# Part of block 0's 31-tap depthwise convolution moved to TensorE, later cache-tail writes, and an overlapped epilogue for the last two blocks

A Trainium2 kernel in raw Bass for eight cores, reviewed for correctness before it was run.

## The reference

~~~python
import jax, jax.numpy as jnp
from jax import lax
import numpy as np
D_MODEL = 1024
BATCH = 16
SEQ = 4096
DEPTH = 1
DEC_BATCH = 32
DEC_SEQ = 64
PAST_LEN = 4096
CHUNK = 64
D_MIX = D_MODEL
D_A = D_MIX // 2
D_B = D_MIX - D_A
D_IN = 2 * D_A + 3 * D_B
CONV_A_WIDTH = 31
CONV_B_WIDTH = 3
D_FF = -(-8 * D_MODEL // (3 * 256)) * 256
EPS = 1e-6
kernel_name = "hybrid_conformer_shortconv_stream_step"
def rms_norm(x, g):
    x32 = x.astype(jnp.float32)
    y = x32 * lax.rsqrt(jnp.mean(x32 * x32, axis=-1, keepdims=True) + EPS)
    return (y * g.astype(jnp.float32)).astype(x.dtype)
def layer_norm(x, g, b):
    x32 = x.astype(jnp.float32)
    mu = jnp.mean(x32, axis=-1, keepdims=True)
    xc = x32 - mu
    y = xc * lax.rsqrt(jnp.mean(xc * xc, axis=-1, keepdims=True) + EPS)
    return (y * g.astype(jnp.float32) + b.astype(jnp.float32)).astype(x.dtype)
def causal_dwconv(u, hist, w):
    k = w.shape[0]
    up = jnp.concatenate([hist.astype(u.dtype), u], axis=1)
    y = lax.conv_general_dilated(
        up, w[:, None, :].astype(u.dtype), window_strides=(1,), padding="VALID",
        dimension_numbers=("NWC", "WIO", "NWC"), feature_group_count=u.shape[-1])
    return y, up[:, up.shape[1] - (k - 1):, :]
def mixer(h, hist_a, hist_b, w_in, conv_a_w, conv_a_b, ln_g, ln_b, conv_b_w, w_out):
    p = jnp.einsum("btd,de->bte", h, w_in)
    a_val, a_gate, g_b, g_c, v = jnp.split(
        p, [D_A, 2 * D_A, 2 * D_A + D_B, 2 * D_A + 2 * D_B], axis=-1)
    a = a_val * jax.nn.sigmoid(a_gate)
    a, new_a = causal_dwconv(a, hist_a, conv_a_w)
    a = jax.nn.silu(layer_norm(a + conv_a_b, ln_g, ln_b))
    u, new_b = causal_dwconv(g_c * v, hist_b, conv_b_w)
    bo = g_b * u
    out = jnp.einsum("bte,ed->btd", jnp.concatenate([a, bo], axis=-1), w_out)
    return out, new_a, new_b
def swiglu(h, w_gate_up, w_down):
    gu = jnp.einsum("btd,df->btf", h, w_gate_up)
    g, u = jnp.split(gu, 2, axis=-1)
    return jnp.einsum("btf,fd->btd", jax.nn.silu(g) * u, w_down)
def setup_inputs(seed: int = 0) -> dict:
    key = jax.random.key(seed)
    ks = jax.random.split(key, 20)
    n = jax.random.normal
    f32 = jnp.float32
    return {
        "x_prompt": n(ks[0], (BATCH, SEQ, D_MODEL), f32),
        "x_sample": n(ks[1], (DEC_BATCH, DEC_SEQ, D_MODEL), f32),
        "cache_conv_a": 0.5 * n(ks[2], (DEPTH, DEC_BATCH, CONV_A_WIDTH - 1, D_A), f32),
        "cache_conv_b": 0.5 * n(ks[3], (DEPTH, DEC_BATCH, CONV_B_WIDTH - 1, D_B), f32),
        "norm_mix_pre": 1.0 + 0.01 * n(ks[4], (DEPTH, D_MODEL), f32),
        "norm_mix_post": 1.0 + 0.01 * n(ks[5], (DEPTH, D_MODEL), f32),
        "w_in": n(ks[6], (DEPTH, D_MODEL, D_IN), f32) * D_MODEL ** -0.5,
        "conv_a_w": n(ks[7], (DEPTH, CONV_A_WIDTH, D_A), f32) * CONV_A_WIDTH ** -0.5,
        "conv_a_b": 0.01 * n(ks[8], (DEPTH, D_A), f32),
        "conv_a_ln_g": 1.0 + 0.01 * n(ks[9], (DEPTH, D_A), f32),
        "conv_a_ln_b": 0.01 * n(ks[10], (DEPTH, D_A), f32),
        "conv_b_w": n(ks[11], (DEPTH, CONV_B_WIDTH, D_B), f32) * CONV_B_WIDTH ** -0.5,
        "w_out": n(ks[12], (DEPTH, D_MIX, D_MODEL), f32) * D_MIX ** -0.5,
        "norm_ffn_pre": 1.0 + 0.01 * n(ks[13], (DEPTH, D_MODEL), f32),
        "norm_ffn_post": 1.0 + 0.01 * n(ks[14], (DEPTH, D_MODEL), f32),
        "w_gate_up": n(ks[15], (DEPTH, D_MODEL, 2 * D_FF), f32) * D_MODEL ** -0.5,
        "w_down": n(ks[16], (DEPTH, D_FF, D_MODEL), f32) * D_FF ** -0.5,
    }
def reference(x_prompt, x_sample, cache_conv_a, cache_conv_b, norm_mix_pre, norm_mix_post,
              w_in, conv_a_w, conv_a_b, conv_a_ln_g, conv_a_ln_b, conv_b_w, w_out,
              norm_ffn_pre, norm_ffn_post, w_gate_up, w_down):
    def run(x, hists_a, hists_b):
        new_as, new_bs = [], []
        for l in range(DEPTH):
            m, na, nb = mixer(rms_norm(x, norm_mix_pre[l]), hists_a[l], hists_b[l],
                              w_in[l], conv_a_w[l], conv_a_b[l], conv_a_ln_g[l],
                              conv_a_ln_b[l], conv_b_w[l], w_out[l])
            x = x + rms_norm(m, norm_mix_post[l])
            f = swiglu(rms_norm(x, norm_ffn_pre[l]), w_gate_up[l], w_down[l])
            x = x + rms_norm(f, norm_ffn_post[l])
            new_as.append(na)
            new_bs.append(nb)
        return x, jnp.stack(new_as), jnp.stack(new_bs)
    nb_p = x_prompt.shape[0]
    zeros_a = jnp.zeros((DEPTH, nb_p, CONV_A_WIDTH - 1, D_A), x_prompt.dtype)
    zeros_b = jnp.zeros((DEPTH, nb_p, CONV_B_WIDTH - 1, D_B), x_prompt.dtype)
    y_prompt, conv_a_prompt, conv_b_prompt = run(x_prompt, zeros_a, zeros_b)
    y_sample, conv_a_sample, conv_b_sample = run(x_sample, cache_conv_a, cache_conv_b)
    return (y_prompt, y_sample, conv_a_prompt, conv_b_prompt, conv_a_sample, conv_b_sample)
~~~

## The kernel before

This version passed the check below.

Parts that the change does not touch are left out, as marked.

~~~python
import numpy as np
import concourse.bass as bass
import concourse.mybir as mybir
from concourse.bass_utils import run_bass_kernel_spmd
F32 = mybir.dt.float32
BF16 = mybir.dt.bfloat16
AF = mybir.ActivationFunctionType
ALU = mybir.AluOpType
D = 1024
DA = 512
DB = 512
DIN = 2560
DFF = 2816
KA = 31
KB = 3
EPS = 1e-6
NDC = 8
NFC = 22
NPAR = 37
RING = 8
NTMP = 9
N_CORES = 8
E_ORDER = [0, 4, 1, 5, 2, 6, 3, 7, 12, 16, 8, 13, 17, 9, 14, 18, 10, 15, 19, 11]
class _Op:
    __slots__ = ("eng", "fn", "deps", "idx", "signal", "dma_slot", "dma_val", "waits", "sigval")
class Prog:
    ENGS = ("pe", "act", "dve", "pool", "sp")
# ... lines 28 to 103 left out
    def emit_engine(self, e, eng, esem, dsem):
        for o in self.ops[e]:
# ... lines 106 to 111 left out
            if o.dma_slot is not None:
                ins.then_inc(dsem[o.dma_slot], 16)
            elif o.signal:
                ins.then_inc(esem[e], 1)
class _Psum:
    def __init__(self):
        self.held = [False] * 8
        self.stamp = [0] * 8
        self.clock = 0
    def alloc1(self):
        free = [b for b in range(8) if not self.held[b]]
        assert free, "out of PSUM banks"
# ... lines 124 to 126 left out
    def alloc_pair(self):
# ... lines 128 to 131 left out
        return b
    def release(self, *banks):
        for b in banks:
            assert self.held[b]
# ... lines 136 to 138 left out
def build_program(NP, SEQ, NS, LS=64):
    assert SEQ % 512 == 0 and (NS * LS) % 128 == 0 and NS * (KA - 1) <= 128
    nc = bass.Bass("TRN2", target_bir_lowering=False)
    P = Prog()
    PS = _Psum()
    def din(name, shape, dt=F32):
        return nc.dram_tensor(name, list(shape), dt, kind="ExternalInput").ap()
    def dout(name, shape, dt=F32):
        return nc.dram_tensor(name, list(shape), dt, kind="ExternalOutput").ap()
# ... lines 148 to 171 left out
    ws_in = nc.dram_tensor("ws_in", [10, 128, 2048], BF16, kind="Internal").ap()
    ws_gu = nc.dram_tensor("ws_gu", [NFC, 128, 2048], BF16, kind="Internal").ap()
    ws_dn = nc.dram_tensor("ws_dn", [12, 128, 2048], BF16, kind="Internal").ap()
    from contextlib import ExitStack
    es = ExitStack()
    def sb(name, shape, dt=F32):
        return es.enter_context(nc.sbuf_tensor(name, list(shape), dt))
# ... lines 179 to 203 left out
    ps = es.enter_context(nc.psum_tensor("ps", [128, 4096], F32))
# ... lines 205 to 207 left out
    tmp_pinned = set()
    def new_tmp(pin=False):
        while True:
            i = cnt["tmp"] % NTMP
# ... lines 212 to 244 left out
    ST_IN = [("act", 0), ("act", 1), ("h", 0), ("h", 1)]
# ... lines 246 to 248 left out
    gpool = {"ap": [("act", 0), ("act", 1)], "pos": 0}
    def set_pool(ap):
        gpool["ap"] = ap
        gpool["pos"] = 0
# ... lines 253 to 255 left out
    stored = set()
    def cast_stage(rs):
        for item in list(pending):
            if rs is None or any(r in rs for r in item[0]):
# ... lines 260 to 368 left out
    IN_COLS = [0, 512, 256, 768, 1536, 2048, 1024, 1792, 2304, 1280]
# ... lines 370 to 384 left out
    P.op("dve", lambda e: e.memset(eps_t[:], EPS), writes=["eps_t"])
    def load_gb():
        for i, g in enumerate((g_post1, g_post2)):
            P.op("act", lambda e, i=i, g=g: e.dma_start(out=gb_t[i][:], in_=g[0, :].partition_broadcast(128)),
# ... lines 389 to 442 left out
    def make_blocks():
# ... lines 444 to 458 left out
        for k0 in range(0, NS, spb):
# ... lines 460 to 466 left out
            b.xrows = [xs[k0 * LS + t * 128:k0 * LS + (t + 1) * 128, :] for t in range(b.TT)]
            b.yrows = [ys[k0 * LS + t * 128:k0 * LS + (t + 1) * 128, :] for t in range(b.TT)]
            blks.append(b)
        for i, b in enumerate(blks):
# ... lines 471 to 476 left out
        blks[1].mh = [(mixH[:, c, :], ("mixH", c)) for c in range(4)]
        last = blks[-1]
        last.h, last.hr = x_t[1 - last.buf], ("x", 1 - last.buf)
        return blks
    blocks = make_blocks()
# ... lines 482 to 488 left out
    def load_x(b, q="act"):
        for tt in range(b.TT):
            P.op(q, lambda e, tt=tt: e.dma_start(out=x_t[b.buf][:, tt, :], in_=b.xrows[tt]),
                 writes=[("x", b.buf, tt)], dma_slot=("x", q, b.buf, tt))
    def phase_hist(b):
        if not b.first:
            return
        if b.kind == "p":
            for c in range(4):
                P.op("pool", lambda e, c=c: e.memset(aview(a_ext, c, b, 0, KA - 1, KA - 1), 0.0), writes=[("ahist", c)])
                P.op("pool", lambda e, c=c: e.memset(aview(cv_ext, c, b, 0, KB - 1, KB - 1), 0.0), writes=[("bhist", c)])
            return
        s0, ns = b.seqs[0], b.nseg
        for (cache, K1, buf, hname) in ((cache_a, KA - 1, a_ext, "ahist"), (cache_b, KB - 1, cv_ext, "bhist")):
            stg, stg_r = b.cst[hname]
            rows = ns * K1
            tb1 = PS.alloc1()
            def _tr(e, stg=stg, rows=rows, tb1=tb1):
                ins = None
                for c in range(4):
                    ins = e.transpose(out=bank(tb1)[:, c * 128:c * 128 + rows], in_=stg[0:rows, c * 128:(c + 1) * 128],
                                      identity=ident_f[0:rows, 0:rows])
                return ins
            P.op("pe", _tr, reads=[stg_r, "ident_f"], writes=[("ps", tb1)])
            tmp_pinned.discard(stg_r[1])
            gain = 2.0 if hname == "ahist" else 1.0
            for c in range(4):
                P.op("dve", lambda e, c=c, tb1=tb1, rows=rows, K1=K1, buf=buf, gain=gain: e.tensor_scalar(
                    out=aview(buf, c, b, 0, K1, K1),
                    in0=bank(tb1)[:, c * 128:c * 128 + rows].rearrange("p (s k) -> p s k", k=K1),
                    scalar1=gain, scalar2=None, op0=ALU.mult),
                    reads=[("ps", tb1)], writes=[(hname, c)])
            PS.release(tb1)
    def load_cache(b):
        if b.kind == "p":
            return
        s0, ns = b.seqs[0], b.nseg
        b.cst = {}
        for (cache, K1, hname) in ((cache_a, KA - 1, "ahist"), (cache_b, KB - 1, "bhist")):
            stg, stg_r = new_tmp(pin=True)
            b.cst[hname] = (stg, stg_r)
# ... lines 530 to 532 left out
    def phase0_sq(b):
        ss4, ss4_r = new_st4()
        for tt in range(b.TT):
            P.op("act", lambda e, tt=tt: e.activation(out=xn_t[tt], in_=x_t[b.buf][:, tt, :], func=AF.Square,
                                                      scale=1.0 / 32.0, accum_out=ss4[:, tt:tt + 1]),
                 reads=[("x", b.buf, tt)], writes=[ss4_r, ("xn", tt)])
        b.r4 = rstd(ss4, ss4_r, b.TT)
    def phase0_scale(b):
        r4, r4_r = b.r4
        for tt in range(b.TT):
            P.op("act", lambda e, tt=tt: e.activation(out=xn_t[tt], in_=x_t[b.buf][:, tt, :], func=AF.Copy,
                                                      scale=r4[:, tt:tt + 1]),
                 reads=[("x", b.buf, tt), r4_r], writes=[("xn", tt)])
    def phase0_tr(b):
        for tt in range(b.TT):
            norm_tr(xn_t[tt], ("xn", tt), b.xT, b.xTr, tt)
    def win_mm(b, piece, q):
        N = b.TT * 128
        bk = PS.alloc1()
        slot, srs = piece
        wv = slot.rearrange("p (dc e) -> p dc e", dc=NDC)
        def _mm(e):
            ins = None
            for dc in range(NDC):
                ins = e.matmul(out=bank(bk, N), lhsT=wv[:, dc, q * 128:(q + 1) * 128], rhs=b.xT[:, dc, 0:N],
                               start=(dc == 0), stop=(dc == NDC - 1))
            return ins
        P.op("pe", _mm, reads=srs + [(b.xTr, t) for t in range(b.TT)], writes=[("ps", bk)])
        return bk
    def p1_chunk(b, c, pv, pg, aux=None):
        N = b.TT * 128
        bv = win_mm(b, pv, c % 2)
        bg = win_mm(b, pg, c % 2)
        sg, sg_r = new_tmp()
        P.op("act", lambda e: e.activation(out=sg[:, 0:N], in_=bank(bg, N), func=AF.Tanh, scale=0.5),
             reads=[("ps", bg)], writes=[sg_r])
        if aux is None:
            dst, dst_r = aview(a_ext, c, b, KA - 1, b.L, KA - 1), [("abody", c)]
        else:
            dst, dst_r = aux[c]
        P.op("dve", lambda e: e.scalar_tensor_tensor(
            out=dst, in0=nview(sg[:, 0:N], b), scalar=1.0, in1=nview(bank(bv, N), b), op0=ALU.add, op1=ALU.mult),
            reads=[("ps", bv), sg_r], writes=dst_r)
        PS.release(bv, bg)
    def phaseA1p1(b):
        for c in range(4):
# ... lines 579 to 581 left out
            if c % 2 == 1:
                W.done(2)
            yield
    def p2_get(g):
        return W.get("in", 4 + 3 * g), W.get("in", 5 + 3 * g), W.get("in", 6 + 3 * g)
    def p2_chunk(b, c, pieces, mid=None):
        N = b.TT * 128
        pc, pv, pg = pieces
        q = c % 2
        bvv = win_mm(b, pv, q)
        bgc = win_mm(b, pc, q)
        if mid is not None:
            mid(c)
        bgb = win_mm(b, pg, q)
        vs, vs_r = new_tmp()
        P.op("act", lambda e: e.activation(out=vs[:, 0:N], in_=bank(bvv, N), func=AF.Copy),
             reads=[("ps", bvv)], writes=[vs_r])
        P.op("dve", lambda e: e.tensor_tensor(
            out=aview(cv_ext, c, b, KB - 1, b.L, KB - 1), in0=nview(bank(bgc, N), b), in1=nview(vs[:, 0:N], b), op=ALU.mult),
            reads=[("ps", bgc), vs_r], writes=[("bbody", c)])
        u, u_r = new_tmp()
        P.op("dve", lambda e: e.tensor_scalar(
            out=nview(u[:, 0:N], b), in0=aview(cv_ext, c, b, 0, b.L, KB - 1), scalar1=pT[:, c, 34:35], scalar2=None, op0=ALU.mult),
            reads=[("bbody", c), ("bhist", c), "pT"], writes=[u_r])
        for k in range(1, KB):
            P.op("dve", lambda e, k=k: e.scalar_tensor_tensor(
                out=nview(u[:, 0:N], b), in0=aview(cv_ext, c, b, k, b.L, KB - 1), scalar=pT[:, c, 34 + k:35 + k],
                in1=nview(u[:, 0:N], b), op0=ALU.mult, op1=ALU.add),
                reads=[("bbody", c), ("bhist", c), "pT", u_r], writes=[u_r])
        mh, mh_r = b.mh[c]
        P.op("dve", lambda e: e.tensor_tensor(out=mh[:, 0:N], in0=bank(bgb, N), in1=u[:, 0:N], op=ALU.mult),
             reads=[("ps", bgb), u_r], writes=[mh_r])
        PS.release(bgc, bvv, bgb)
    def phaseA1p2(b, mid=None):
        for c in range(4):
            if c % 2 == 0:
                pieces = p2_get(c // 2)
            p2_chunk(b, c, pieces, mid)
            if c % 2 == 1:
                W.done(3)
            yield
    def phase_conv(b, skew=3):
        N = b.TT * 128
        acv = [nview(ac_t[:, c, 0:N], b) for c in range(4)]
        def first(c):
            P.op("act", lambda e: e.activation(out=acv[c], in_=aview(a_ext, c, b, 0, b.L, KA - 1), func=AF.Identity,
                                               scale=pT[:, c, 0:1], bias=pT[:, c, 31:32]),
                 reads=[("abody", c), ("ahist", c), "pT"], writes=[("ac", c)])
        def rest():
            for _, c, k in sorted((k + skew * c, c, k) for c in range(4) for k in range(1, KA)):
                P.op("dve", lambda e, c=c, k=k: e.scalar_tensor_tensor(
                    out=acv[c], in0=aview(a_ext, c, b, k, b.L, KA - 1), scalar=pT[:, c, k:k + 1], in1=acv[c],
                    op0=ALU.mult, op1=ALU.add),
                    reads=[("abody", c), ("ahist", c), "pT", ("ac", c)], writes=[("ac", c)])
                yield
        return first, rest()
    def phase_tail(b, which, cs=range(4), en="pool"):
        buf, K1, body, hist = (a_ext, KA - 1, "abody", "ahist") if which == "a" else (cv_ext, KB - 1, "bbody", "bhist")
        if b.last:
            if which == "a":
                dst = na_p if b.kind == "p" else na_s
            else:
                dst = nb_p if b.kind == "p" else nb_s
            for si, s in enumerate(b.seqs):
                tb1 = PS.alloc1()
                def _t1(e, si=si, tb1=tb1):
                    ins = None
                    for c in range(4):
                        ins = e.transpose(out=bank(tb1)[0:K1, c * 128:(c + 1) * 128],
                                          in_=aview(buf, c, b, b.L, K1, K1)[:, si, :], identity=ident_f[:])
                    return ins
                P.op("pe", _t1, reads=[(body, c) for c in range(4)] + [(hist, c) for c in range(4)] + ["ident_f"],
                     writes=[("ps", tb1)])
                og, og_r = new_tmp()
                osc = 0.5 if which == "a" else 1.0
                P.op("act", lambda e, tb1=tb1, og=og, osc=osc: e.activation(out=og[0:K1, :], in_=bank(tb1)[0:K1, :], func=AF.Copy, scale=osc),
                     reads=[("ps", tb1)], writes=[og_r])
                PS.release(tb1)
                P.op("act", lambda e, s=s, og=og: e.dma_start(out=dst[s, :, :], in_=og[0:K1, :]),
                     reads=[og_r], writes=[("out", which, b.kind, s)], dma_slot=("o" + which, si))
        else:
            for c in cs:
                P.op(en, lambda e, c=c: e.tensor_copy(out=buf[:, c, 0:K1], in_=buf[:, c, b.L:b.L + K1]),
                     reads=[(body, c), (hist, c)], writes=[(hist, c)])
    def phase_ln(b):
        N = b.TT * 128
        def tadd(o, o_r, x, x_r, y, y_r):
            P.op("dve", lambda e: e.tensor_tensor(out=o, in0=x, in1=y, op=ALU.add), reads=[x_r, y_r], writes=[o_r])
        sqs = []
        for c in range(4):
            sq, sq_r = new_tmp(pin=True)
            P.op("act", lambda e, c=c, sq=sq: e.activation(out=sq[:, 0:N], in_=ac_t[:, c, 0:N], func=AF.Square),
                 reads=[("ac", c)], writes=[sq_r])
            sqs.append((sq[:, 0:N], sq_r))
        s0, s0_r = new_tmp(pin=True)
        s1, s1_r = new_tmp()
        tadd(s0[:, 0:N], s0_r, ac_t[:, 0, 0:N], ("ac", 0), ac_t[:, 1, 0:N], ("ac", 1))
        tadd(s1[:, 0:N], s1_r, ac_t[:, 2, 0:N], ("ac", 2), ac_t[:, 3, 0:N], ("ac", 3))
        tadd(s0[:, 0:N], s0_r, s0[:, 0:N], s0_r, s1[:, 0:N], s1_r)
        tadd(sqs[0][0], sqs[0][1], *sqs[0], *sqs[1])
        tadd(sqs[2][0], sqs[2][1], *sqs[2], *sqs[3])
        tadd(sqs[0][0], sqs[0][1], *sqs[0], *sqs[2])
        yield
        bm = PS.alloc1()
        be = PS.alloc1()
        P.op("pe", lambda e: e.matmul(out=bank(bm, N), lhsT=ones_f[:], rhs=s0[:, 0:N], start=True, stop=True),
             reads=[s0_r, "ones_f"], writes=[("ps", bm)])
        P.op("pe", lambda e: e.matmul(out=bank(be, N), lhsT=ones_f[:], rhs=sqs[0][0], start=True, stop=True),
             reads=[sqs[0][1], "ones_f"], writes=[("ps", be)])
        for _, r in sqs:
            tmp_pinned.discard(r[1])
        tmp_pinned.discard(s0_r[1])
        msq, msq_r = new_tmp()
        P.op("act", lambda e: e.activation(out=msq[:, 0:N], in_=bank(bm, N), func=AF.Square), reads=[("ps", bm)], writes=[msq_r])
        rs, rs_r = new_tmp(pin=True)
        P.op("dve", lambda e: e.tensor_tensor(out=rs[:, 0:N], in0=bank(be, N), in1=msq[:, 0:N], op=ALU.subtract),
             reads=[("ps", be), msq_r], writes=[rs_r])
        PS.release(be)
        P.op("act", lambda e: e.activation(out=rs[:, 0:N], in_=rs[:, 0:N], func=AF.Ln, bias=eps_t[:, 0:1]),
             reads=[rs_r, "eps_t"], writes=[rs_r])
        P.op("act", lambda e: e.activation(out=rs[:, 0:N], in_=rs[:, 0:N], func=AF.Exp, scale=-0.5), reads=[rs_r], writes=[rs_r])
        yield
        for c in range(4):
            z, z_r = new_tmp()
            P.op("dve", lambda e, c=c, z=z: e.tensor_tensor(out=z[:, 0:N], in0=ac_t[:, c, 0:N], in1=bank(bm, N), op=ALU.subtract),
                 reads=[("ac", c), ("ps", bm)], writes=[z_r])
            P.op("dve", lambda e, z=z: e.tensor_tensor(out=z[:, 0:N], in0=z[:, 0:N], in1=rs[:, 0:N], op=ALU.mult),
                 reads=[z_r, rs_r], writes=[z_r])
            P.op("act", lambda e, c=c, z=z: e.activation(out=mixT[:, c, 0:N], in_=z[:, 0:N], func=AF.Silu,
                                                        scale=pT[:, c, 32:33], bias=pT[:, c, 33:34]),
                 reads=[z_r, "pT"], writes=[("mixT", c)])
            if c == 3:
                PS.release(bm)
                tmp_pinned.discard(rs_r[1])
            if c % 2 == 1:
                yield
    def hres(b, tt):
        return (b.hr, tt) if b.hr == "h" else b.hr + (tt,)
    yq = []
    def put_y():
        while yq:
            b, u = yq.pop(0)
            P.op("sp", lambda e, b=b, u=u: e.dma_start(out=b.yrows[u], in_=b.h[:, u, :]),
                 reads=[hres(b, u)], writes=[("out", "y", b.bi, u)], dma_slot=("y", u))
    def phaseB(b, en="pool"):
        T = {}
        def sa(tt):
            pb = PS.alloc_pair()
            def _mm(e):
                ins = None
                for half in range(2):
                    for cc in range(NDC):
                        m = mixT[:, cc, tt * 128:(tt + 1) * 128] if cc < 4 else b.mh[cc - 4][0][:, tt * 128:(tt + 1) * 128]
                        ins = e.matmul(out=bank(pb + half), lhsT=m, rhs=wo_sb[:, cc, half * 512:(half + 1) * 512],
                                       start=(cc == 0), stop=(cc == NDC - 1))
                return ins
            P.op("pe", _mm, reads=[("wo", 0), ("wo", 1)] + [("mixT", cc) for cc in range(4)] + [r for _, r in b.mh],
                 writes=[("ps", pb), ("ps", pb + 1)])
            ss, ss_r = new_st()
            P.op("act", lambda e: e.activation(out=xn_t[tt], in_=bank(pb, 1024), func=AF.Square,
                                               scale=1.0 / 32.0, accum_out=ss),
                 reads=[("ps", pb), ("ps", pb + 1)], writes=[ss_r, ("xn", tt)])
            T[tt] = (pb,) + rstd(ss, ss_r, 1, en)
        def sb_(tt):
            pb, r, r_r = T[tt]
            P.op("dve", lambda e: e.scalar_tensor_tensor(
                out=b.h[:, tt, :], in0=bank(pb, 1024), scalar=r[:, 0:1], in1=gb_t[0][:], op0=ALU.mult, op1=ALU.mult),
                reads=[("ps", pb), ("ps", pb + 1), r_r, ("gb", 0)], writes=[hres(b, tt)])
            PS.release(pb, pb + 1)
            P.op("dve", lambda e: e.tensor_tensor(out=b.h[:, tt, :], in0=b.h[:, tt, :], in1=x_t[b.buf][:, tt, :], op=ALU.add),
                 reads=[hres(b, tt), ("x", b.buf, tt)], writes=[hres(b, tt)])
        def sc(tt):
            ss2, ss2_r = new_st()
            P.op("act", lambda e: e.activation(out=xn_t[tt], in_=b.h[:, tt, :], func=AF.Square,
                                               scale=1.0 / 32.0, accum_out=ss2),
                 reads=[hres(b, tt)], writes=[ss2_r, ("xn", tt)])
            T[tt] = rstd(ss2, ss2_r, 1, en)
        def sd(tt):
            r2, r2_r = T[tt]
            P.op("act", lambda e: e.activation(out=xn_t[tt], in_=b.h[:, tt, :], func=AF.Copy, scale=r2[:, 0:1]),
                 reads=[hres(b, tt), r2_r], writes=[("xn", tt)])
        if b.TT == 4:
            order = [(sa, 0), (sa, 1), (sb_, 0), (sa, 2), (sc, 0), (sb_, 1), (sc, 1), (sa, 3), (sb_, 2), (sd, 0),
                     (sc, 2), (sb_, 3), (sd, 1), (sc, 3), (sd, 2), (sd, 3)]
        else:
            order = [(sa, 0), (sa, 1), (sb_, 0), (sc, 0), (sb_, 1), (sd, 0), (sc, 1), (sd, 1)]
        cut = len(order) if b.TT < 4 else len(order) - 3
        for f, tt in order[:cut]:
            f(tt)
        return [lambda f=f, tt=tt: f(tt) for f, tt in order[cut:]]
    def hn_tr(b, tt):
        if tt < b.TT:
            norm_tr(xn_t[tt], ("xn", tt), hnT, "hnT", tt)
    def phaseD(b):
        N = b.TT * 128
        for j in range(NFC):
            q = j % 2
            if q == 0:
                pg, pu = W.get("gu", j), W.get("gu", j + 1)
            pb = PS.alloc_pair()
            def _mm(e, pg=pg, pu=pu, pb=pb, q=q):
                ins = None
                for gu, pc in enumerate((pg, pu)):
                    wv = pc[0].rearrange("p (dc e) -> p dc e", dc=NDC)
                    for dc in range(NDC):
                        ins = e.matmul(out=bank(pb + gu, N), lhsT=wv[:, dc, q * 128:(q + 1) * 128], rhs=hnT[:, dc, 0:N],
                                       start=(dc == 0), stop=(dc == NDC - 1))
                return ins
            P.op("pe", _mm, reads=pg[1] + pu[1] + [("hnT", t) for t in range(b.TT)], writes=[("ps", pb), ("ps", pb + 1)])
            sg, sg_r = new_tmp()
            P.op("act", lambda e, pb=pb, sg=sg: e.activation(out=sg[:, 0:N], in_=bank(pb, N), func=AF.Silu),
                 reads=[("ps", pb)], writes=[sg_r])
            P.op("dve", lambda e, pb=pb, sg=sg, j=j: e.tensor_tensor(out=actT[:, j, 0:N], in0=bank(pb + 1, N), in1=sg[:, 0:N], op=ALU.mult),
                 reads=[("ps", pb + 1), sg_r], writes=[("actT", j)])
            PS.release(pb, pb + 1)
            if q == 1:
                W.done(2)
            yield
    def phaseE_half(b, half):
        banks = []
        for _ in range((b.TT + 1) // 2):
            p_ = PS.alloc_pair()
            banks += [p_, p_ + 1]
        for extra in banks[b.TT:]:
            PS.release(extra)
        banks = banks[:b.TT]
        for q in range(6):
            nfc = 4 if q < 5 else 2
            slot, srs = W.get("dn", half * 6 + q)
            sl = slot.rearrange("p (fc d) -> p fc d", fc=4)
            def _mm(e, q=q, nfc=nfc, sl=sl):
                ins = None
                for f in range(nfc):
                    fc = 4 * q + f
                    for tt in range(b.TT):
                        ins = e.matmul(out=bank(banks[tt]), lhsT=actT[:, fc, tt * 128:(tt + 1) * 128], rhs=sl[:, f, :],
                                       start=(fc == 0), stop=(fc == NFC - 1))
                return ins
            P.op("pe", _mm, reads=srs + [("actT", 4 * q + f) for f in range(nfc)],
                 writes=[("ps", bk) for bk in banks])
            W.done(1)
            yield
        ss, ss_r = new_st4()
        for tt in range(b.TT):
            jk, jk_r = new_tmp()
            P.op("act", lambda e, tt=tt, jk=jk: e.activation(out=jk[:], in_=bank(banks[tt]), func=AF.Square,
                                                            scale=1.0 / 32.0, accum_out=ss[:, tt:tt + 1]),
                 reads=[("ps", banks[tt])], writes=[ss_r, jk_r])
            if half == 0:
                P.op("act", lambda e, tt=tt: e.activation(out=cv_ext[:, tt, 2:514], in_=bank(banks[tt]), func=AF.Copy),
                     reads=[("ps", banks[tt]), ss_r], writes=[("bbody", tt)])
        if half == 0:
            b.ss0 = (ss, ss_r)
            PS.release(*banks)
        else:
            b.ebanks = banks
            s0, s0_r = b.ss0
            P.op("pool", lambda e: e.tensor_tensor(out=ss[:, 0:b.TT], in0=ss[:, 0:b.TT], in1=s0[:, 0:b.TT], op=ALU.add),
                 reads=[ss_r, s0_r], writes=[ss_r])
            b.er4 = rstd(ss, ss_r, b.TT)
    def phaseE_epi(b):
        banks = b.ebanks
        r4, r4_r = b.er4
        ts = {}
        def stt(tt, half):
            t, t_r = new_tmp()
            r = r4[:, tt:tt + 1]
            if half == 0:
                P.op("dve", lambda e: e.scalar_tensor_tensor(
                    out=t[:], in0=cv_ext[:, tt, 2:514], scalar=r, in1=gb_t[1][:, 0:512], op0=ALU.mult, op1=ALU.mult),
                    reads=[("bbody", tt), r4_r, ("gb", 1)], writes=[t_r])
            else:
                P.op("dve", lambda e: e.scalar_tensor_tensor(
                    out=t[:], in0=bank(banks[tt]), scalar=r, in1=gb_t[1][:, 512:1024], op0=ALU.mult, op1=ALU.mult),
                    reads=[("ps", banks[tt]), r4_r, ("gb", 1)], writes=[t_r])
                PS.release(banks[tt])
            ts[tt, half] = (t, t_r)
        def add(tt, half):
            t, t_r = ts[tt, half]
            P.op("dve", lambda e: e.tensor_tensor(
                out=b.h[:, tt, half * 512:(half + 1) * 512], in0=b.h[:, tt, half * 512:(half + 1) * 512], in1=t[:], op=ALU.add),
                reads=[hres(b, tt), t_r], writes=[hres(b, tt)])
        for tt in range(0, b.TT, 2):
            for u in (tt, tt + 1):
                stt(u, 1)
            yield
            for u in (tt, tt + 1):
                stt(u, 0)
                add(u, 1)
                add(u, 0)
                yq.append((b, u))
            yield
    def step(g, n=1):
        for _ in range(n):
            next(g, None)
    def drain(g):
        for _ in g:
            pass
    seq = [("in", k) for k in range(10)]
    for i in range(nblk):
        seq += [("gu", k) for k in range(NFC)] + [("dn", k) for k in range(12)]
        if i + 2 < nblk:
            seq += [("in", k) for k in range(10)]
    W = Ring(seq)
    none = iter(())
    NLATE = 2
    def run(fs):
        for f in fs:
            f()
    def startup():
        b0, b1 = blocks[0], blocks[1]
        load_x(b0, "sp")
        W.limit = 1
        W.fill()
        phase_hist(b0)
        phase0_sq(b0)
        W.limit = 4
        W.fill()
        load_x(b1, "sp")
        phase0_scale(b0)
        phase0_tr(b0)
        W.limit = 8
        W.fill()
        first, conv = phase_conv(b0, 5)
        P1 = [W.get("in", k) for k in range(4)]
        for c in range(4):
            p1_chunk(b0, c, P1[c // 2 * 2], P1[c // 2 * 2 + 1])
            first(c)
            step(conv, (4, 10, 6, 6)[c])
            if c == 1:
                phase0_sq(b1)
        phase0_scale(b1)
        step(conv, 6)
        phase0_tr(b1)
        aux = []
        for c in range(4):
            ap = h_t[:, c // 2, (c % 2) * 512:(c % 2) * 512 + 512]
            aux.append((nview(ap, b1), [("h", c // 2), ("hx", c)] if c % 2 == 0 else [("hx", c)]))
        cast_stage(None)
        for c in range(4):
            p1_chunk(b1, c, P1[c // 2 * 2], P1[c // 2 * 2 + 1], aux)
            step(conv, 4)
        W.limit = 10
        W.done(4)
        prep_out_dn([("actT", 8)])
        load_gb()
        P2 = p2_get(0)
        for c in range(2):
            p2_chunk(b0, c, P2)
            phase_tail(b0, "b", [c], "dve")
            step(conv, 3)
        cast_stage(None)
        W.limit = 12
        W.fill()
        for c in range(2):
            p2_chunk(b1, c, P2)
            step(conv, 3)
        W.done(3)
        P2 = p2_get(1)
        for c in range(2, 4):
            p2_chunk(b0, c, P2)
            phase_tail(b0, "b", [c], "dve")
            step(conv, 3)
        cast_stage(None)
        W.limit = 14
        W.fill()
        flush_stores()
        drain(conv)
        phase_tail(b0, "a", range(4), "dve")
        cast_stage(None)
        W.limit = len(seq)
        W.fill()
        ln = phase_ln(b0)
        step(ln, 2)
        for c in range(4):
            dst = aview(a_ext, c, b1, KA - 1, b1.L, KA - 1)
            P.op("act", lambda e, dst=dst, c=c: e.activation(out=dst, in_=aux[c][0], func=AF.Copy),
                 reads=[("h", c // 2), ("hx", c)], writes=[("abody", c)])
        drain(ln)
        first, b1.conv = phase_conv(b1)
        for c in range(4):
            first(c)
        btail = phaseB(b0, "act")
        p2_chunk(b1, 2, P2)
        run(btail)
        step(b1.conv, 3)
        p2_chunk(b1, 3, P2)
        step(b1.conv, 3)
        set_pool(pool_of("D", b0))
        W.done(3)
        W.lag = 3
        for tt in range(b0.TT):
            hn_tr(b0, tt)
        phase_tail(b1, "b")
    def driver():
        startup()
        for i in range(nblk):
            cur = blocks[i]
            b = blocks[i + 1] if i + 1 < nblk else None
            nb = blocks[i + 2] if i + 2 < nblk else None
            conv = b.conv if b is not None else none
            ln = none
            early = b is not None and nb is None
            late = i < NLATE
            if i < NLATE:
                cast_stage([("actT", j) for j in range(NFC)])
            if nb is not None and not late:
                load_x(nb)
            for j, _ in enumerate(phaseD(cur)):
                step(conv, 8 if early else 4)
                if early and j >= 16:
                    if j == 16:
                        drain(conv)
                        phase_tail(b, "a")
                        ln = phase_ln(b)
                    step(ln)
                if nb is not None and late and j == 17:
                    cast_stage(None)
                    flush_stores()
                    load_x(nb, "sp")
                if nb is not None and j == (20 if late else 7):
                    phase0_sq(nb)
                if nb is not None and not late and j == 13:
                    phase0_scale(nb)
            set_pool(pool_of("pre", cur))
            for j, _ in enumerate(phaseE_half(cur, 0)):
                step(conv, 4)
                if nb is not None and late and j == 0:
                    phase0_scale(nb)
                if nb is not None and j == 3:
                    phase0_tr(nb)
            drain(conv)
            if b is not None and not early:
                phase_tail(b, "a")
                ln = phase_ln(b)
            if early:
                drain(ln)
                run(phaseB(b))
            for j, _ in enumerate(phaseE_half(cur, 1)):
                if j >= 1:
                    step(ln)
                if early and j >= 3 and j - 3 < b.TT:
                    hn_tr(b, j - 3)
                if nb is not None and j == 3:
                    load_cache(nb)
            drain(ln)
            epi = phaseE_epi(cur)
            if nb is None:
                drain(epi)
                put_y()
                continue
            for _ in phaseA1p1(nb):
                step(epi)
                step(ln)
            drain(epi)
            drain(ln)
            phase_hist(nb)
            first, nb.conv = phase_conv(nb)
            for c in range(4):
                first(c)
            put_y()
            btail = phaseB(b)
            set_pool(pool_of("mid", b))
            def mid(c):
                if c >= 1:
                    hn_tr(b, c)
                if c == 1:
                    hn_tr(b, 0)
            for c, _ in enumerate(phaseA1p2(nb, mid)):
                if c == 0:
                    run(btail)
                step(nb.conv, (0, 2, 3, 3)[c])
                if c == 2:
                    set_pool(pool_of("D", b))
            phase_tail(nb, "b")
    driver()
    out_res = [r for r in P.lastw if isinstance(r, tuple) and r and r[0] == "out"]
    P.op("sp", lambda e: e.nop(), reads=out_res)
    P.finalize()
    dma_slots = list(P.dma_cnt.keys())
    esem = {e: es.enter_context(nc.semaphore(f"sem_{e}")) for e in Prog.ENGS}
    dsem = {s: es.enter_context(nc.semaphore(f"dsem_{i}")) for i, s in enumerate(dma_slots)}
    with nc.Block() as block:
        @block.tensor
        def _(e):
            P.emit_engine("pe", e, esem, dsem)
        @block.scalar
        def _(e):
            P.emit_engine("act", e, esem, dsem)
        @block.vector
        def _(e):
            P.emit_engine("dve", e, esem, dsem)
        @block.gpsimd
        def _(e):
            P.emit_engine("pool", e, esem, dsem)
        @block.sync
        def _(e):
            P.emit_engine("sp", e, esem, dsem)
    es.close()
    return nc
def make_in_maps(n_cores, inputs, NP, NS):
    f = lambda a: np.ascontiguousarray(np.asarray(a, dtype=np.float32))
    ident = np.eye(128, dtype=np.float32)
    maps = []
    for c in range(n_cores):
        m = {
            "x_p": f(inputs["x_prompt"][c * NP:(c + 1) * NP]),
            "x_s": f(inputs["x_sample"][c * NS:(c + 1) * NS]),
# ... lines 1090 to 1111 left out
def kernel(**inputs):
    B, SEQ = inputs["x_prompt"].shape[0], inputs["x_prompt"].shape[1]
    BS, LS = inputs["x_sample"].shape[0], inputs["x_sample"].shape[1]
    NP, NS = B // N_CORES, BS // N_CORES
# ... lines 1116 to 1120 left out
~~~

## The change

The startup phase is bound by VectorE running the 31-tap convolution of block 0, so 28 of channel group 3's taps go to TensorE as fp32 matmuls with diagonal weight matrices that accumulate in one held PSUM bank. The diagonals are built once into SBUF that is idle at that time: the end of `actT` and the two `gb_t` tiles, with `load_gb()` moved behind their last use. ScalarE adds the bias while it evacuates the bank, and VectorE adds the last three taps. At the end of sequences the cache-tail outputs move to points where the engines have slack, and the epilogue of the next-to-last block releases its PSUM banks first and then overlaps the last block's FFN.

~~~diff
--- before.py
+++ after.py
@@ -619,17 +619,17 @@
             p2_chunk(b, c, pieces, mid)
             if c % 2 == 1:
                 W.done(3)
             yield
-    def phase_conv(b, skew=3):
+    def phase_conv(b, skew=3, kpe=0):
         N = b.TT * 128
         acv = [nview(ac_t[:, c, 0:N], b) for c in range(4)]
         def first(c):
             P.op("act", lambda e: e.activation(out=acv[c], in_=aview(a_ext, c, b, 0, b.L, KA - 1), func=AF.Identity,
                                                scale=pT[:, c, 0:1], bias=pT[:, c, 31:32]),
                  reads=[("abody", c), ("ahist", c), "pT"], writes=[("ac", c)])
         def rest():
-            for _, c, k in sorted((k + skew * c, c, k) for c in range(4) for k in range(1, KA)):
+            for _, c, k in sorted((k + skew * c, c, k) for c in range(4) for k in range(kpe if c == 3 and kpe else 1, KA)):
                 P.op("dve", lambda e, c=c, k=k: e.scalar_tensor_tensor(
                     out=acv[c], in0=aview(a_ext, c, b, k, b.L, KA - 1), scalar=pT[:, c, k:k + 1], in1=acv[c],
                     op0=ALU.mult, op1=ALU.add),
                     reads=[("abody", c), ("ahist", c), "pT", ("ac", c)], writes=[("ac", c)])
@@ -838,9 +838,9 @@
             s0, s0_r = b.ss0
             P.op("pool", lambda e: e.tensor_tensor(out=ss[:, 0:b.TT], in0=ss[:, 0:b.TT], in1=s0[:, 0:b.TT], op=ALU.add),
                  reads=[ss_r, s0_r], writes=[ss_r])
             b.er4 = rstd(ss, ss_r, b.TT)
-    def phaseE_epi(b):
+    def phaseE_epi(b, allfirst=False):
         banks = b.ebanks
         r4, r4_r = b.er4
         ts = {}
         def stt(tt, half):
@@ -860,17 +860,28 @@
             t, t_r = ts[tt, half]
             P.op("dve", lambda e: e.tensor_tensor(
                 out=b.h[:, tt, half * 512:(half + 1) * 512], in0=b.h[:, tt, half * 512:(half + 1) * 512], in1=t[:], op=ALU.add),
                 reads=[hres(b, tt), t_r], writes=[hres(b, tt)])
+        if allfirst:
+            for u in range(b.TT):
+                stt(u, 1)
+                tmp_pinned.add(ts[u, 1][1][1])
+            yield
         for tt in range(0, b.TT, 2):
-            for u in (tt, tt + 1):
-                stt(u, 1)
-            yield
+            if not allfirst:
+                for u in (tt, tt + 1):
+                    stt(u, 1)
+                yield
+            else:
+                for u in (tt, tt + 1):
+                    tmp_pinned.discard(ts[u, 1][1][1])
             for u in (tt, tt + 1):
                 stt(u, 0)
                 add(u, 1)
                 add(u, 0)
                 yq.append((b, u))
+            if allfirst:
+                put_y()
             yield
     def step(g, n=1):
         for _ in range(n):
             next(g, None)
@@ -887,11 +898,32 @@
     NLATE = 2
     def run(fs):
         for f in fs:
             f()
+    KPE = 28
+    def diag(k):
+        if k < 12:
+            ap = actT[:, 16:22, :].rearrange("p j t -> p (j t)").bitcast(F32)
+            return ap[:, k * 128:(k + 1) * 128], [("actT", 16 + k // 2), ("dg", k)]
+        i, j = (k - 12) // 8, (k - 12) % 8
+        return gb_t[i][:, j * 128:(j + 1) * 128], [("gb", i), ("dg", k)]
+    def build_diags():
+        for k in range(KPE):
+            ap, rs = diag(k)
+            P.op("dve", lambda e, ap=ap, k=k: e.tensor_scalar(out=ap, in0=ident_f[:], scalar1=pT[:, 3, k:k + 1], scalar2=None, op0=ALU.mult),
+                 reads=["ident_f", "pT"], writes=[rs[1]])
+    def pe_conv(b, bk, ks):
+        def _mm(e):
+            ins = None
+            for k in ks:
+                ins = e.matmul(out=bank(bk), lhsT=diag(k)[0], rhs=a_ext[:, 3, k:k + 512], start=(k == 0), stop=(k == KPE - 1))
+            return ins
+        rs = [r for k in ks for r in diag(k)[1]]
+        P.op("pe", _mm, reads=rs + [("abody", 3), ("ahist", 3)], writes=[("ps", bk)])
     def startup():
         b0, b1 = blocks[0], blocks[1]
         load_x(b0, "sp")
+        build_diags()
         W.limit = 1
         W.fill()
         phase_hist(b0)
         phase0_sq(b0)
@@ -901,18 +933,21 @@
         phase0_scale(b0)
         phase0_tr(b0)
         W.limit = 8
         W.fill()
-        first, conv = phase_conv(b0, 5)
+        first, conv = phase_conv(b0, 5, KPE)
+        cbk = PS.alloc1()
         P1 = [W.get("in", k) for k in range(4)]
         for c in range(4):
             p1_chunk(b0, c, P1[c // 2 * 2], P1[c // 2 * 2 + 1])
-            first(c)
+            if c < 3:
+                first(c)
             step(conv, (4, 10, 6, 6)[c])
             if c == 1:
                 phase0_sq(b1)
+        pe_conv(b0, cbk, range(10))
         phase0_scale(b1)
-        step(conv, 6)
+        step(conv, 20)
         phase0_tr(b1)
         aux = []
         for c in range(4):
             ap = h_t[:, c // 2, (c % 2) * 512:(c % 2) * 512 + 512]
@@ -920,17 +955,21 @@
         cast_stage(None)
         for c in range(4):
             p1_chunk(b1, c, P1[c // 2 * 2], P1[c // 2 * 2 + 1], aux)
             step(conv, 4)
+        pe_conv(b0, cbk, range(10, KPE))
         W.limit = 10
         W.done(4)
         prep_out_dn([("actT", 8)])
-        load_gb()
         P2 = p2_get(0)
         for c in range(2):
             p2_chunk(b0, c, P2)
             phase_tail(b0, "b", [c], "dve")
             step(conv, 3)
+        P.op("act", lambda e: e.activation(out=ac_t[:, 3, :], in_=bank(cbk), func=AF.Identity, bias=pT[:, 3, 31:32]),
+             reads=[("ps", cbk), "pT"], writes=[("ac", 3)])
+        PS.release(cbk)
+        load_gb()
         cast_stage(None)
         W.limit = 12
         W.fill()
         for c in range(2):
@@ -974,8 +1013,9 @@
             hn_tr(b0, tt)
         phase_tail(b1, "b")
     def driver():
         startup()
+        epi = none
         for i in range(nblk):
             cur = blocks[i]
             b = blocks[i + 1] if i + 1 < nblk else None
             nb = blocks[i + 2] if i + 2 < nblk else None
@@ -987,8 +1027,12 @@
                 cast_stage([("actT", j) for j in range(NFC)])
             if nb is not None and not late:
                 load_x(nb)
             for j, _ in enumerate(phaseD(cur)):
+                if b is not None and b.last and j == 3:
+                    phase_tail(b, "b")
+                if b is None:
+                    step(epi)
                 step(conv, 8 if early else 4)
                 if early and j >= 16:
                     if j == 16:
                         drain(conv)
@@ -1011,9 +1055,10 @@
                 if nb is not None and j == 3:
                     phase0_tr(nb)
             drain(conv)
             if b is not None and not early:
-                phase_tail(b, "a")
+                if not b.last:
+                    phase_tail(b, "a")
                 ln = phase_ln(b)
             if early:
                 drain(ln)
                 run(phaseB(b))
@@ -1021,15 +1066,19 @@
                 if j >= 1:
                     step(ln)
                 if early and j >= 3 and j - 3 < b.TT:
                     hn_tr(b, j - 3)
+                if b is not None and not early and b.last and j == 3:
+                    phase_tail(b, "a")
                 if nb is not None and j == 3:
                     load_cache(nb)
             drain(ln)
-            epi = phaseE_epi(cur)
+            epi = phaseE_epi(cur, nb is None)
             if nb is None:
-                drain(epi)
-                put_y()
+                step(epi)
+                if b is None:
+                    drain(epi)
+                    put_y()
                 continue
             for _ in phaseA1p1(nb):
                 step(epi)
                 step(ln)
@@ -1052,9 +1101,10 @@
                     run(btail)
                 step(nb.conv, (0, 2, 3, 3)[c])
                 if c == 2:
                     set_pool(pool_of("D", b))
-            phase_tail(nb, "b")
+            if not nb.last:
+                phase_tail(nb, "b")
     driver()
     out_res = [r for r in P.lastw if isinstance(r, tuple) and r and r[0] == "out"]
     P.op("sp", lambda e: e.nop(), reads=out_res)
     P.finalize()
~~~

## The check

The check is the build for the chip, then a run in the instruction-level simulator with its race detector on. The run must end, and the outputs must be finite and agree with the reference within bounds. The ways it can end:

A. it passes
B. a data race: two accesses to the same memory (SBUF, PSUM or DRAM) that nothing orders, a PSUM bank conflict among them
C. a semaphore race: a wait that different increments can meet, or an increment or clear that is not ordered with a wait and can change what the wait sees
D. deadlock or hang: instructions wait on each other for ever, whether the build finds the cycle, the simulator stops, or the run times out
E. NaN or inf turns up in an output or on the way
F. wrong values: finite, but they differ from the reference by more than the check allows
G. a read of memory that was never written or still holds another tile's data, or an access out of bounds
H. the build refuses the kernel: no space, an operand or instruction that the hardware rules do not allow, or a check of the builder such as low-precision accumulation
I. the chip stops the program with an error

## The review, before the run

**Diagonal storage (least trust).** `build_diags` writes `actT[:, 16:22, :]` and `gb_t`, but declares only `("dg", k)`.
- Sizes fit. Six slices of 512 bf16 give 1536 fp32, which is 12 diagonals. Two `gb_t` tiles of 1024 fp32 give 16. The total is 28 = `KPE`.
- `pe_conv` reads `("dg", k)` and also `("actT", 16 + k // 2)` or `("gb", i)`. Later writers (`phaseD`, `load_gb`) therefore wait for the matmuls, and through them for the VectorE builds.
- `load_gb()` now comes after both `pe_conv` calls and before `phaseB(b0)` reads `("gb", 0)`.
- An undeclared writer of slices 16–21 between the build and the matmuls would race. The visible staging names are `("act", 0)`, `("act", 1)`, `("h", 0)` and `("h", 1)`. Two fp32 stages of 2048 occupy exactly slices 0–15, though the mapping itself is not shown.
- `pT` and `ident_f` must be written before `startup()`. Nothing visible inside startup writes them, so top-level setup is the likely place.

**PSUM accumulation.** `cbk` stays held from `PS.alloc1()` until the evacuation is emitted.
- `start=(k == 0)` occurs once. The second call continues at k = 10, and other groups use other banks. The Trainium skill's PSUM page says a first matmul clears written-bits only in its own bank and quadrants, so they cannot disturb the partial sum.
- `phaseE_half` already accumulates over several ops.
- The visible peak is `p2_chunk`'s three banks plus this one.

**Matmul operands.** `a_ext` is already transposed against `ident_f`, so it is fp32 like the diagonals. Full-width fp32 matmuls already exist with `ones_f`. `a_ext[:, 3, k:k + 512]` equals the `aview` of a 512-token prompt block. Its history is zeroed, and all four body chunks are emitted before the first `pe_conv`.

**Tap count and order.** PE does taps 0–27 and VectorE does 28–30.
- The sorted list has 90 + 3 entries. Group 3's keys are 43–45, and the largest other key is 40, so its entries come last.
- Before the evacuation 26 + 20 + 16 + 6 = 68 steps have run, fewer than 90, so no group 3 tap precedes the write of `("ac", 3)`.
- Bias column 31 is added once, and tap 0 is inside the matmuls.
- `phase_tail(b0, "a")` writes `("ahist", 3)` and so waits for the PE reads.

**Tmp ring in the split epilogue.** With `allfirst`, four half-1 results take slots s..s+3 of 9 and are pinned.
- `phaseD` j=0 takes s+4. Slots s and s+1 are then unpinned, and `stt(u, 0)` takes s+5 and s+6.
- At j=1 `phaseD` takes s+7, and the epilogue takes s+8 and then s, whose value is already consumed. Unpinning before the adds overwrites nothing.
- The last block has TT = 2 and needs only four slots.

**Data held over the split.** The half-0 values in `cv_ext` are read in the last block's `phaseD` at j = 0 and 1, and next written in its `phaseE_half(cur, 0)` under the same `("bbody", tt)`. No statistics tile is allocated in between, so `r4` survives. `h_t` is not reused, because the last block's `h` is in `x_t`. All four banks are released before that `phaseD`.

**Deferred tails.** The "b" tail of a last block runs at j=3 of the next `phaseD`, before `phaseE_half` overwrites `cv_ext`. The "a" tail runs at j=3 of `phaseE_half(cur, 1)`, before `phaseA1p1(nb)` writes `a_ext`. At that point four FFN banks, `bm` and the tail bank make six of eight. Only `rs` is pinned, and `load_cache` then pins two more. The early sample block keeps its tail at j=16. If block 1 were a last block, its "b" tail would only repeat the same values.

**Semaphores and deadlock.** Dependencies point back in emission order and engines run in order, so no cycle arises. DMA slots keep their order. The output and `y` slots repeat in the old sequence.

**Numerics.** fp32 products are summed in fp32. The taps come from the same `pT` columns as before, so the scaling is unchanged.

A 0.85, B 0.05, C 0.01, D 0.01, E 0.01, F 0.03, G 0.02, H 0.02, I 0.00

Forecast: A

## The result

The version passed the check. It also gave the right result on a Trainium2 chip.

## Which parts matter

Each of these was run through the same check:

- the change without its part at lines 1015 to 1056 (from `phase_tail(b, "a")`) of the kernel before: passed the check

## Why

Lines 28 to 103, which hold the dependency tracker, are left out. What follows assumes it orders accesses by the declared names, as every `P.op` call suggests. The runs show a pass. The slips named below are read from the code and were not run.

**Diagonals in borrowed SBUF.** `build_diags` declares only `("dg", k)` as written, though it fills `actT[:, 16:22, :]` and `gb_t`. The bridge is `rs = [r for k in ks for r in diag(k)[1]]`. `pe_conv` reads both the `("dg", k)` name and the real owner's name, `("actT", 16 + k // 2)` or `("gb", i)`. A later writer in `phaseD` or `load_gb` therefore waits for the matmuls, and the matmuls wait for the builds. Had `pe_conv` listed only `("dg", k)`, the names would no longer order those writers after it, and any order left would come from other dependencies and the engines' program order. Had `load_gb()` been emitted between the builds and `pe_conv`, it would share no declared name with the builds, and the matmuls could read the loaded gains in place of the diagonals. Its old place was already after both `pe_conv` calls, so that move was not what made the order right.

**The held bank.** `cbk` is allocated before the first chunk and released only after the ACT read is emitted. `start=(k == 0)` is true once over both calls, so taps 10 to 27 add to taps 0 to 9. With `start` true at the first tap of each call, the second call would discard ten taps. The Trainium skill's page "PSUM — Partial Sum Buffer" limits the clearing to the matmul's own bank and quadrants, and other groups use other banks.

**VectorE's last three taps.** The evacuation overwrites `("ac", 3)`, so no group 3 tap may be emitted before it. The steps before it are 26 + 20 + 16 + 6 = 68. Ninety entries of groups 0 to 2 have keys of at most 40, while group 3 has 43 to 45. The margin depends on `KPE`. With 11, the first group 3 tap would have key 26, with 63 entries ahead of it, and step 64 falls before the evacuation. That tap would read `ac_t` before its write and then be lost.

**Split epilogue.** The four half-1 results take slots s to s+3 of `NTMP = 9`. Over the two `phaseD` trips that still need them, allocation runs s+4 to s+8 and then s, whose value is consumed by then. At these counts the pins do not change any slot. They would matter if more temporaries were taken before the adds. The half-0 values in `cv_ext` are read on those two trips, before the last block's `phaseE_half` writes them again.

**Deferred tails.** The "b" tail is emitted at `j == 3` of `phaseD`, before `phaseE_half(cur, 0)` overwrites `cv_ext`. Placed after it, the tail would store FFN sums as the cache. The "a" tail is emitted before `phaseA1p1(nb)` rewrites `a_ext`.

**The run with a part left out.** Restoring lines 1015 to 1056 also passed. That range restores the old "a" tail, the drained epilogue and the unconditional `phase_tail(nb, "b")`, while the `j == 3` call stays. Blocks with `b.last` then emit the "b" tail twice, and that passed too. So the PE convolution does not depend on the tail part. The run does not show which lines elsewhere are needed.

Not settled by what is printed: the staging map behind `("act", 0)` and `("act", 1)`, where `pT` is written, the block counts of the checked shapes, and any gain in time.

## On a chip

The result states that this version also gave the right result on a Trainium2 chip, so correctness there does not rest on the simulator alone. The Trainium skill's page "PSUM — Partial Sum Buffer" says that two engines in one bank and quadrant at once raise an error, and that accumulation bits persist between kernels. The declared names and the single `start` cover both in the code, but nothing shown tells how many chip runs or timings were tried.

## The review in hindsight

The forecast was right. The deciding steps were tracing that `pe_conv` reads the owner's name as well as `("dg", k)`, that `start=(k == 0)` occurs once over both calls, and that 68 steps stay below the 90 entries ahead of group 3's taps.

Two points were correct but left something unsaid. "`load_gb()` now comes after both `pe_conv` calls" is true, but it does not say that the removed `load_gb()` line already stood after `pe_conv(b0, cbk, range(10, KPE))`. The slot count of the split epilogue was correct but stopped short of noticing that the pins alter no slot choice at those counts.

The staging map and the place where `pT` is written were marked as not shown. That was fair, since those lines are left out, and the pass shows only that neither caused a failure in the check.

## What to carry to other kernels

When idle memory is borrowed under a new dependency name, check that every last reader also lists the real owner's name, so that the owner's next write waits for it, and that no access under the owner's name can still be running at the borrowed write or fall between it and that reader. When one accumulation is split over several issue points, check that the start flag is set once and that the bank stays held until its read is emitted. When an interleaved generator is mixed with a later overwrite of the same buffer, count the steps taken before the overwrite against the position of the first dependent entry.
